# A change to a kernel

A Trainium2 kernel in raw Bass. Each change is traced through the code before it is run; then its result is given, and at the end why.

## The inputs

From the reference program:

~~~python
D_MODEL = 1024
BATCH = 1
SEQ = 256
DEPTH = 1
D_MIX = D_MODEL
D_LRU = D_MIX // 2
N_LRU_BLOCKS = 8
LRU_BLOCK = D_LRU // N_LRU_BLOCKS
CONV_WIDTH = 4
RG_C = 8.0
N_HEADS = 8
HEAD_DIM = (D_MIX - D_LRU) // N_HEADS
D_ATTN = N_HEADS * HEAD_DIM
ROT_DIM = HEAD_DIM // 4
ROPE_THETA = 500000.0
MOBA_BLOCK = 256
MOBA_TOPK = 3
Q_CHUNK = 8
MEM_LEN = 256
N_XHEADS = 4
XHEAD_DIM = D_MODEL // N_XHEADS
N_GROUPS = 4
EXPERTS_PER_GROUP = 8
N_EXPERTS = N_GROUPS * EXPERTS_PER_GROUP
EXPERT_TOPK = 2
D_FF_EXPERT = D_MODEL // 2
MOE_ROWS = 128
D_IN = 2 * D_LRU + 3 * D_ATTN
EPS = 1e-6
kernel_name = 'hymba_rglru_moba_hmoe_block'
~~~

The reference program's inputs, by name, type and shape:

~~~text
x: float32 [1, 256, 1024]
mem: float32 [1, 256, 1024]
norm_mix: float32 [1, 1024]
w_in: float32 [1, 1024, 2560]
conv_w: float32 [1, 4, 512]
conv_b: float32 [1, 512]
w_rg: float32 [1, 8, 64, 64]
b_rg: float32 [1, 512]
w_ig: float32 [1, 8, 64, 64]
b_ig: float32 [1, 512]
lru_lambda: float32 [1, 512]
norm_lru_out: float32 [1, 512]
norm_attn_out: float32 [1, 512]
w_out: float32 [1, 1024, 1024]
norm_cross: float32 [1, 1024]
norm_mem: float32 [1, 1024]
w_xq: float32 [1, 1024, 1024]
w_xkv: float32 [1, 1024, 2048]
w_xo: float32 [1, 1024, 1024]
norm_ffn: float32 [1, 1024]
w_router_group: float32 [1, 1024, 4]
b_router_group: float32 [1, 4]
w_router_expert: float32 [1, 1024, 32]
b_router_expert: float32 [1, 32]
w_gate_up: float32 [1, 32, 1024, 1024]
w_down: float32 [1, 32, 512, 1024]
norm_final: float32 [1024]
~~~

## The kernel

This version passes the check below. Parts that the changes do not touch are left out, as marked.

~~~python
from contextlib import ExitStack
import concourse.bass as bass
import numpy as np
from concourse import mybir
F32 = mybir.dt.float32
F32R = mybir.dt.float32r
I32 = mybir.dt.int32
U32 = mybir.dt.uint32
ALU = mybir.AluOpType
ACT = mybir.ActivationFunctionType
AX = mybir.AxisListType
P = 128
D = 1024
S = 256
NH = S // P
KC = D // P
DL = 512
CT = DL // P
CONV = 4
HEADS = 8
HD = 64
HALF_ROT = 8
# ... lines 23 to 25 left out
EXPERTS = 32
PER_GROUP = EXPERTS // GROUPS
FF = 512
EPS = 1e-6
UNIT = 4096
# ... lines 31 to 33 left out
BATCHES = EXPERTS // BATCH
# ... lines 35 to 38 left out
STREAM = ["x_lru", "q", "k", "v", "g_lru", "xk0", "xk1", "out_lru", "out_attn", "xv0",
          "xq0", "xq1", "xv1", "xo0", "xo1"]
BY_COLUMNS = {"x_lru", "g_lru", "xk0", "xk1", "xq0", "xq1"}
HALVES = 2 * len(STREAM)
HALF = UNIT // 2
RAW = 4
# ... lines 45 to 51 stand in the diff
for _name, _cols in (("norm_mix", KC), ("norm_mem", KC), ("norm_cross", KC), ("norm_ffn", KC),
                     ("norm_lru_out", CT), ("norm_attn_out", CT), ("conv_b", CT), ("b_rg", CT),
                     ("b_ig", CT), ("lru_lambda", CT), ("conv_w", CONV * CT)):
    PARAMS[_name] = (sum(n for _, n in PARAMS.values()), _cols)
N_PARAMS = sum(n for _, n in PARAMS.values())
# ... lines 57 to 66 stand in the diff
        a, n = CONSTS[name]
        t[:, a:a + n] = value
    i = np.arange(P)
    put("ident", np.eye(P))
    put("before", i[:, None] < i[None, :])
    put("causal", np.where(np.arange(S)[None, :] - P <= i[:, None], 0.0, -BIG))
    put("ones", 1.0)
    put("iota", np.arange(EXPERTS + 1)[None, :])
    rot = 2 * HALF_ROT
    inv_freq = np.float32(500000.0) ** (-np.arange(0, rot, 2, dtype=np.float32) / np.float32(rot))
# ... lines 77 to 83 stand in the diff
def lay_out_dense(inputs):
    def columns(name, a):
        return np.asarray(inputs[name])[0].reshape(KC, P, -1).transpose(1, 0, 2)[:, :, a:a + 512]
    source = {"x_lru": ("w_in", 0), "g_lru": ("w_in", 512), "q": ("w_in", 1024), "k": ("w_in", 1536), "v": ("w_in", 2048),
              "xk0": ("w_xkv", 0), "xk1": ("w_xkv", 512), "xv0": ("w_xkv", 1024), "xv1": ("w_xkv", 1536),
              "xq0": ("w_xq", 0), "xq1": ("w_xq", 512), "xo0": ("w_xo", 0), "xo1": ("w_xo", 512)}
    t = np.zeros((HALVES, P, HALF), np.float32)
    for m in range(HALVES):
        name, part = STREAM[m // 2], m % 2
# ... lines 93 to 99 left out
        t[m] = block.reshape(P, HALF)
    return t
def lay_out_experts(inputs):
    gate_up = np.asarray(inputs["w_gate_up"])[0].reshape(EXPERTS, 2, CT, P, 2 * FF).transpose(0, 3, 1, 2, 4)
    down = np.asarray(inputs["w_down"])[0].reshape(EXPERTS, CT, P, 2, 512).transpose(0, 2, 3, 1, 4)
    return np.concatenate([gate_up.reshape(EXPERTS, P, 2 * UNIT), down.reshape(EXPERTS, P, UNIT)], axis=2)
def lay_out_late(inputs):
    router = np.zeros((D, N_ROUTES), np.float32)
    bias = np.full((1, N_ROUTES), -BIG, np.float32)
    for name, a, n in (("group", 0, GROUPS), ("expert", EIGHT, EXPERTS)):
# ... lines 110 to 112 left out
    for n, name in enumerate(("w_rg", "w_ig")):
        w = np.asarray(inputs[name])[0]
        for b in range(w.shape[0]):
            r = HD * (b % 2)
            blocks[r:r + HD, n, b // 2, r:r + HD] = w[b]
    return np.concatenate([router.reshape(KC, P, N_ROUTES).transpose(1, 0, 2).reshape(P, -1),
                           np.broadcast_to(bias, (P, N_ROUTES)), blocks.reshape(P, -1)], axis=1)
# ... lines 120 to 127 stand in the diff
JOBS += [(f"gl{c}", 1) for c in range(2)]
JOBS += [("s0e", 1), ("s0o", 1)] + [(f"s1{c}", 1) for c in range(4)]
JOBS += [(f"xk{c}", 1) for c in range(4)]
JOBS += [(f"Tp{c}", 1) for c in range(6)]
JOBS += [(f"out{c}", 1) for c in (0, 1)] + [(f"pv{c}", 2) for c in range(2)]
JOBS += [(f"out{c}", 1) for c in (4, 5)] + [("ss", 1)] + [(f"out{c}", 1) for c in (2, 3, 6, 7)]
JOBS += [(f"Th{c}", 2) for c in (0, 1)] + [(f"xv{c}", 1) for c in (0, 1)] + [(f"Th{c}", 2) for c in (2, 3)]
JOBS += [(f"xq{c}", 1) for c in range(4)] + [("xv2", 1)]
JOBS += [(f"xs{c}", 2) for c in range(4)] + [("xv3", 1)]
JOBS += [(f"Txp{c}", 1) for c in range(4)]
JOBS += [(f"xpv{c}", 2) for c in range(4)]
JOBS += [(f"xo{c}", 1) for c in range(4)]
JOBS += [("Tf0", 1), ("Tf1", 1), ("Tf2", 1), ("route0", 1), ("rank0", 1), ("route1", 1), ("Tf3", 1), ("Tf4", 1), ("rank1", 1),
         ("over", 1)]
BANKS = 8
# ... lines 143 to 147 left out
_fills, _reads = [0] * BANKS, [0] * BANKS
for _n, (_name, _parts) in enumerate(JOBS):
    _b = LATE.get(_name, _n % BANKS)
    BANK_OF[_name], FREED_BEFORE[_name] = _b, _reads[_b]
    _fills[_b] += 1
    _reads[_b] += _parts
    FILLS[_name], FREED_AFTER[_name] = _fills[_b], _reads[_b]
READS_IN_A = list(_reads)
def block_kernel(nc, x, mem, dense, w_expert, norm_final, early, late, out):
    with ExitStack() as ctx:
        def sb(name, shape, dt=F32):
            return ctx.enter_context(nc.sbuf_tensor(name, shape, dt))[:]
        def sem(name):
            return ctx.enter_context(nc.semaphore(name))
        with (nc.sbuf_tensor("landing", [P, 2 * UNIT], F32) as landing,
              nc.sbuf_tensor("split_w", [P, 3 * UNIT], F32R) as split_w,
              nc.sbuf_tensor("split_act", [P, 2 * UNIT], F32R) as split_act,
              nc.sbuf_tensor("work", [P, 4 * UNIT], F32) as work):
            landing, split_w, split_act, work = landing[:], split_w[:], split_act[:], work[:]
        ring = sb("ring", [P, UNITS * UNIT])
        ctab = sb("ctab", [P, N_CONSTS + N_PARAMS])
        after_routing = sb("after_routing", [P, D])
        latetab = after_routing[:, 0:(KC + 1) * N_ROUTES]
        res = sb("res", [P, NH, D])
        xg = sb("xg", [P, KC, P])
        ybuf = sb("ybuf", [P, D])
        small = sb("small", [P, 9 * P])
        more_hidT = sb("more_hidT", [P, P])
        take, gtake = (small[:, a:a + NH * P].rearrange("p (h e s) -> p h e s", h=NH, e=BATCH) for a in (0, 2 * P))
        ntake = sb("ntake", [P, NH, P])
        give = small[:, 4 * P:6 * P]
        th, hid = (small[:, a:a + P] for a in (6 * P, 7 * P))
        hidTs = (small[:, 8 * P:9 * P], more_hidT)
        rankm_more = sb("rankm", [P, NH, EXPERTS + BATCH])
# ... lines 182 to 187 stand in the diff
        psum = ctx.enter_context(nc.psum_tensor("psum", [P, BANKS, 512], F32))[:]
        def unit(u):
            return ring[:, u * UNIT:(u + 1) * UNIT]
        def scratch(u, off, n):
# ... lines 192 to 194 left out
        def const(name):
            a, n = CONSTS[name]
            return ctab[:, a:a + n]
        def param(name, c=None):
            a, n = PARAMS[name][0] + N_CONSTS, PARAMS[name][1]
            return ctab[:, a:a + n] if c is None else ctab[:, a + c:a + c + 1]
        def bank(b):
            return psum[:, b, :]
        def pb(job):
            return bank(BANK_OF[job])
        ident, ones, iota = const("ident"), const("ones"), const("iota")
        cos = const("cos").rearrange("p (h r) -> p h r", h=NH)
        sin = const("sin").rearrange("p (h r) -> p h r", h=NH)
# ... lines 208 to 214 left out
        sqT = tiles(scratch(7, 1024, 2048), KC)
        PAD = S + CONV - 1
        xlp = tiles(scratch(8, 0, CT * PAD))
# ... lines 218 to 221 left out
        xkT = tiles(scratch(9, 0, 2048), KC)
# ... lines 223 to 228 left out
        xqT = tiles(scratch(10, 2048, 2048), KC)
        pTa = tiles(scratch(9, 2048, 2048), HEADS)
        pTb = tiles(scratch(8, 2064, 1024), HEADS)
        rope = scratch(10, 1024, 1024).rearrange("p (k n) -> p k n", k=4)
# ... lines 233 to 238 stand in the diff
        route_bias = latetab[:, KC * N_ROUTES:]
        def pair(src, off, c):
            return tuple(src[:, off + HALF * part:off + HALF * part + HALF].rearrange("p (c t) -> p c t", c=c)
                         for part in range(2))
        def slot(m, c):
            return pair(split_w, UNIT * (m % SLOTS_W), c)
        xs_ = pair(split_act, 0, KC)
        ys_ = xs_
        hs_ = xs_
        ms_ = pair(split_act, UNIT, KC)
        by_half = split_act[:, 0:UNIT].rearrange("p (h s c t) -> p s c h t", h=NH, s=2, c=KC)
        os_ = tuple(by_half[:, part] for part in range(2))
        def raw(m, c):
            return landing[:, HALF * (m % RAW):HALF * (m % RAW) + HALF].rearrange("p (c t) -> p c t", c=c)
        def chunks_of(m):
            return KC if STREAM[m // 2] in BY_COLUMNS else CT
        def rt(n, m=EXPERTS):
            return small[:, 256 + 64 * n:256 + 64 * n + NH * m].rearrange("p (h e) -> p h e", h=NH)
        logit = small[:, 640:720].rearrange("p (h e) -> p h e", h=NH)
# ... lines 258 to 260 left out
        def half_source(m):
            return dense[m].rearrange("p (c n) -> p c n", c=chunks_of(m))
        loaded = [[sem(f"loaded{u}_{side}") for side in range(2)] for u in range(UNITS)]
        whole_loaded = [sem(f"whole_loaded{j}") for j in range(BATCH)]
        filled = [sem(f"filled{b}") for b in range(BANKS)]
# ... lines 266 to 283 stand in the diff
        gelu_arg, gelu_tanh = sem("gelu_arg"), sem("gelu_tanh")
        ylru_ready, ylru_squared, ylru_hi, ylru_lo = sem("ylru_ready"), sem("ylru_squared"), sem("ylru_hi"), sem("ylru_lo")
        squares_added = sem("squares_added")
        rope_done = sem("rope_done")
# ... lines 288 to 313 left out
        ov_x = tiles(spare(9, 0, 2048), KC)
# ... lines 315 to 319 left out
        SUB, FINAL = 8, 12
# ... lines 321 to 327 left out
        def await_read(eng, job):
            eng.wait_ge(freed[BANK_OF[job]], FREED_AFTER[job])
        def await_first_read(eng, job):
            eng.wait_ge(freed[BANK_OF[job]], FREED_BEFORE[job] + 1)
        def await_split(eng, m):
            eng.wait_ge(w_lo, m + 1)
        def await_half_used(eng, m):
            if LAST_JOB[m]:
                await_fill(eng, LAST_JOB[m])
            else:
                eng.wait_ge(half_used, sum(j is None for j in LAST_JOB[:m + 1]))
        block = ctx.enter_context(nc.Block())
        @block.sync
        def _(sp):
            def load_expert(e, j, part, sides=range(2)):
                u = EXPERT_UNITS[j][part]
                for side in sides:
                    n = slice(HALF * side, HALF * side + HALF)
# ... lines 346 to 355 left out
                sp.dma_start(ring[:, u * UNIT:(u + 3) * UNIT], w_expert[e]).then_inc(whole_loaded[j], 16)
            def load_half(m):
                if m >= RAW:
                    await_split(sp, m - RAW)
# ... lines 360 to 374 stand in the diff
                if m == MIXER_DONE_AT:
                    await_fill(sp, "out7")
                    load_unit(7)
                    load_unit(8)
                load_half(m)
            await_split(sp, HALVES - 4)
# ... lines 381 to 388 left out
            await_split(sp, HALVES - 3)
# ... lines 390 to 393 left out
            for side in range(2):
                await_split(sp, HALVES - 2 + side)
# ... lines 396 to 438 left out
            with sp.If(over > 0):
                sp.wait_ge(scattered, 2 * NH * BATCHES)
                with sp.Fori(0, EXPERTS) as e:
# ... lines 442 to 448 left out
        def _(pe):
            mm, tr = nc.tensor.matmul, nc.tensor.transpose
            def begin(job):
                if FREED_BEFORE[job]:
                    pe.wait_ge(freed[BANK_OF[job]], FREED_BEFORE[job])
                return pb(job)
            def end(ins, job):
                ins.then_inc(filled[BANK_OF[job]], 1)
            def turn(prefix, src, cs=range(4)):
                for c in cs:
                    b = begin(f"{prefix}{c}")
                    for k in range(2):
                        for h in range(NH):
                            i = tr(b[:, 256 * k + P * h:256 * k + P * h + P],
                                   src[:, h, (2 * c + k) * P:(2 * c + k + 1) * P], ident)
                    end(i, f"{prefix}{c}")
            def channels(m, job, src, turned=None):
                await_split(pe, m)
                w = slot(m, KC)
                b = begin(job)
                for c in range(2):
# ... lines 470 to 477 stand in the diff
                end(i, job)
            def tokens_of(src, k, h):
                return src[:, k, h] if len(src.shape) == 4 else src[:, k, P * h:P * h + P]
            def tokens(m, jobs, src, k0, first=True, last=True, turned=None, halves=range(NH)):
                await_split(pe, m)
                w = slot(m, CT)
                for h in halves:
                    b = begin(jobs[h]) if first else pb(jobs[h])
                    for k in range(CT):
                        if turned and h == 0 and k % 2 == 0:
                            await_read(pe, f"{turned}{(k0 + k) // 2}")
                        for n, (t, a) in enumerate(((1, 0), (0, 1), (0, 0))):
                            i = mm(b, tokens_of(src[t], k0 + k, h), w[a][:, k, :],
                                   start=first and k == 0 and n == 0, stop=last and k == CT - 1 and n == 2)
                    if last:
                        end(i, jobs[h])
                if not last and halves[-1] == NH - 1:
                    i.then_inc(half_used, 1)
# ... lines 496 to 511 stand in the diff
            for n, gate in enumerate(("rg", "ig")):
                for c in range(2):
                    b = begin(f"{gate}{c}")
                    for k in range(2):
                        i = mm(b[:, 256 * k:256 * k + 256], bd[:, CT * n + 2 * c + k, :], xc[:, 2 * c + k, :],
                               start=True, stop=True)
                    end(i, f"{gate}{c}")
            tokens_whole(6, ["v0", "v1"], xs_)
            pe.wait_ge(rope_done, 1)
            turn("Tqk", qk)
            channels(8, "gl0", xs_)
            channels(9, "gl1", xs_)
            for c in range(4):
                await_read(pe, f"Tqk{c}")
            def score(n, tok, keys, out_ap):
                r = slice(HD * (n % 2), HD * (n % 2) + HD)
                return mm(out_ap, qkT[r, n // 2, tok], qkT[r, CT + n // 2, keys], start=True, stop=True)
            for job in ("s0e", "s0o"):
                begin(job)
            for n in range(HEADS):
                job = ("s0e", "s0o")[n % 2]
                i = score(n, slice(0, P), slice(0, P), pb(job)[:, P * (n // 2):P * (n // 2) + P])
                if n >= HEADS - 2:
                    end(i, job)
            for c in range(4):
                begin(f"s1{c}")
            for n in range(HEADS):
                job, k = f"s1{2 * (n // 4) + n % 2}", n // 2 % 2
                i = score(n, slice(P, S), slice(0, S), pb(job)[:, 256 * k:256 * k + 256])
                if k:
                    end(i, job)
# ... lines 543 to 704 left out
            def scatter(g, cb, halves):
                pe.wait_ge(y_act, 2 * BATCH * g + (2 * BATCH + cb - 1))
                pe.wait_ge(y_dve, 2 * BATCH * g + (2 * BATCH + cb - 1))
                for h in halves:
                    mm(bank(ACC_BANKS[2 * h + cb]), give[:, P * h:P * h + P], ybuf[:, 512 * cb:512 * cb + 512],
                       start=False, stop=True, skip_group_check=True).then_inc(scattered, 1)
# ... lines 711 to 757 left out
            def turn_hidden(g, j):
                pe.wait_ge(hid_ready, BATCH * g + (j + 1))
                tr(bank(HY)[:, 256:256 + P], hid, ident).then_inc(hid_turned, 1)
# ... lines 761 to 820 left out
            await_y(2 * (EXPERTS - 2))
            turn_hidden(g, 2)
            gate_up(g, 3, 2)
            pe.wait_ge(hidT_ready, EXPERTS - 1)
            turn_hidden(g, 3)
            turn_over(4)
            pe.wait_ge(hidT_ready, EXPERTS)
# ... lines 828 to 830 left out
            await_y(2 * (EXPERTS - 1) - 1)
# ... lines 832 to 839 left out
            with pe.If(over > 0):
# ... lines 841 to 848 left out
                mm(bank(GATHER)[0:1, 0:1], ident[0:1, 0:1], ident[0:1, 0:1], start=True, stop=True).then_inc(ov_added, 1)
# ... lines 850 to 874 left out
        def _(act):
            steps = [0]
            def link(ins):
                steps[0] += 1
                ins.then_inc(act_step, 1)
                act.wait_ge(act_step, steps[0])
            def copy(dst, src, scale=1.0, bias=0.0):
                return nc.scalar.activation(dst, src, ACT.Identity, scale=scale, bias=bias)
            def release(ins, job):
                ins.then_inc(freed[BANK_OF[job]], 1)
            def split_hi(m):
                act.wait_ge(raw_loaded[m % RAW], 16 * (m // RAW + 1))
                if m >= SLOTS_W:
                    await_half_used(act, m - SLOTS_W)
                copy(slot(m, chunks_of(m))[0], raw(m, chunks_of(m))).then_inc(w_hi, 1)
            def sum_squares(src, stage, halves=range(NH)):
                for h in halves:
                    col = SS + 2 * (stage - 1) + h
                    nc.scalar.activation(sq, src[:, h], ACT.Square, accum_out=stat[:, col:col + 1]
                                         ).then_inc(sumsq, 1)
                    act.wait_ge(sumsq, 2 * (stage - 1) + h + 1)
            def scale_half(stage, src, dst):
                act.wait_ge(rstd, stage)
                col = RS + 2 * (stage - 1) + 1
                copy(dst[:, 1], src[:, 1], stat[:, col:col + 1]).then_inc(normed_act, 1)
            def turned_hi(prefix, dst, gain, cs=range(4)):
                for c in cs:
                    await_fill(act, f"{prefix}{c}")
                    for k in range(2):
                        i = copy(dst[0][:, 2 * c + k], pb(f"{prefix}{c}")[:, 256 * k:256 * k + 256],
                                 param(gain, 2 * c + k))
                    release(i, f"{prefix}{c}")
            def plain(job, dst, c=2):
                await_fill(act, job)
                src = pb(job)
                if c == (2, NH):
                    src = src.rearrange("p (c h t) -> p c h t", c=2, h=NH)
# ... lines 912 to 933 stand in the diff
            split_hi(6)
            for h in range(NH):
                plain(f"q{h}", qk[:, h, 0:512], None)
            split_hi(7)
            split_hi(8)
            for h in range(NH):
                plain(f"k{h}", qk[:, h, 512:], None)
            act.wait_ge(lru_params, 1)
            for n, (gate, dst) in enumerate((("rg", gate_r), ("ig", gate_i))):
                for c in range(2):
                    await_fill(act, f"{gate}{c}")
                    for k in range(2):
                        t = 2 * c + k
                        release(nc.scalar.activation(dst[:, t], pb(f"{gate}{c}")[:, 256 * k:256 * k + 256], ACT.Tanh,
                                                     scale=0.5, bias=lru[:, 4 * n + t:4 * n + t + 1]), f"{gate}{c}")
            for c in range(2):
                await_read(act, f"rg{c}")
            for t in range(CT):
                i = nc.scalar.activation(decay[:, t], gate_r[:, t], ACT.Exp, scale=lru[:, 28 + t:29 + t],
                                         bias=lru[:, 28 + t:29 + t])
            i.then_inc(decay_ready, 1)
            for t in range(CT):
                i = nc.scalar.activation(gate_r[:, t], gate_r[:, t], ACT.Tanh, scale=lru[:, 8 + t:9 + t],
                                         bias=lru[:, 8 + t:9 + t])
# ... lines 958 to 960 left out
            split_hi(9)
            split_hi(10)
            for h in range(NH):
                plain(f"v{h}", v[:, h], None)
# ... lines 965 to 1063 left out
            def hidden(g, j):
# ... lines 1065 to 1068 left out
                if j == 0:
                    act.wait_ge(turned, g + 1)
                    copy(give, bank(HY)[:, 0:S]).then_inc(give_ready, 1)
                act.wait_ge(hid_turned, n)
                copy(hidTs[j % 2], bank(HY)[:, 256:256 + P]).then_inc(hidT_ready, 1)
# ... lines 1074 to 1094 left out
            with act.If(over > 0):
                with act.Fori(0, EXPERTS) as e:
                    for h in range(NH):
                        n = NH * e + (h + 1)
                        act.wait_ge(ov_gu, n)
                        nc.scalar.activation(ov_th, bank(4), ACT.Tanh, scale=0.5).then_inc(ov_tanh, 1)
                        act.wait_ge(ov_hidT_done, n)
                        copy(ov_ht, bank(HY)).then_inc(ov_hidT, 1)
                act.wait_ge(ov_added, NH * EXPERTS + 1)
            for cb in range(2):
                for h in range(NH):
                    act.wait_ge(scattered, 2 * NH * (BATCHES - 1) + 2 * cb + h + 1)
                    col = SS + FINAL + 2 * cb + h
                    nc.scalar.activation(final_squares[:, 0:512], bank(ACC_BANKS[2 * h + cb]), ACT.Square,
                                         accum_out=stat[:, col:col + 1]).then_inc(final_sq, 1)
                    act.wait_ge(final_sq, 2 * cb + h + 1)
            for h in range(NH):
                act.wait_ge(final_gain, h + 1)
                act.wait_ge(final_rstd, h + 1)
                copy(fin[:, h, 0:512], fin[:, h, 0:512], stat[:, RS + FINAL + h:RS + FINAL + h + 1]).then_inc(final_act, 1)
            act.wait_ge(final_act, 2)
            act.wait_ge(final_dve, 2)
# ... lines 1117 to 1135 stand in the diff
            nc.gpsimd.tensor_tensor(gate_r, gx, gx, ALU.mult).then_inc(pool_step, 1)
            pool.wait_ge(pool_step, 1)
            nc.gpsimd.tensor_scalar(gate_r, gate_r, GELU_CUBE, 1.0, ALU.mult, ALU.add).then_inc(pool_step, 1)
            pool.wait_ge(pool_step, 2)
            nc.gpsimd.tensor_tensor(gate_r, gate_r, gx, ALU.mult).then_inc(gelu_arg, 1)
            for part in range(2):
# ... lines 1142 to 1144 left out
                else:
                    pool.wait_ge(ylru_squared, 1)
                t = CT * part
                nc.gpsimd.tensor_tensor(sqT[:, t:t + 2], sqT[:, t:t + 2], sqT[:, t + 2:t + 4], ALU.add).then_inc(pool_step, 1)
# ... lines 1149 to 1155 stand in the diff
                pool.wait_ge(meansq, 4 + h)
                power(6 + h, 1, rstd)
            for h in range(NH):
                pool.wait_ge(final_ms, h + 1)
                power(FINAL + h, 1, final_rstd)
        @block.vector
        def _(dve):
            steps = [0]
            V = nc.vector
            def link(ins):
                steps[0] += 1
                ins.then_inc(dve_step, 1)
                dve.wait_ge(dve_step, steps[0])
            def release(ins, job):
                ins.then_inc(freed[BANK_OF[job]], 1)
            def mean(col, n, width):
                return V.tensor_scalar(stat[:, MS + col:MS + col + n], stat[:, SS + col:SS + col + n],
                                       1.0 / width, EPS, ALU.mult, ALU.add)
            def split_lo(m):
                dve.wait_ge(w_hi, m + 1)
                hi, lo = slot(m, chunks_of(m))
                V.tensor_tensor(lo, raw(m, chunks_of(m)), hi.bitcast(F32), ALU.subtract).then_inc(w_lo, 1)
            def mean_squares(stage):
                dve.wait_ge(sumsq, 2 * stage)
                mean(2 * (stage - 1), 2, D).then_inc(meansq, 1)
            def scale_half(stage, src, dst):
                dve.wait_ge(rstd, stage)
                col = RS + 2 * (stage - 1)
                V.tensor_scalar(dst[:, 0], src[:, 0], stat[:, col:col + 1], None, ALU.mult).then_inc(normed_dve, 1)
            def rest(dst, src, gain, hi):
                return V.scalar_tensor_tensor(dst, src, gain, hi.bitcast(F32), ALU.mult, ALU.subtract)
            def turned_lo(prefix, dst, gain, cs=range(4)):
                for c in cs:
                    await_first_read(dve, f"{prefix}{c}")
                    for k in range(2):
                        t = 2 * c + k
                        i = rest(dst[1][:, t], pb(f"{prefix}{c}")[:, 256 * k:256 * k + 256], param(gain, t), dst[0][:, t])
                    release(i, f"{prefix}{c}")
            def plain(job, dst, c=2):
                await_fill(dve, job)
                src = pb(job).rearrange("p (c t) -> p c t", c=c) if c else pb(job)
# ... lines 1197 to 1232 stand in the diff
            dve.wait_ge(zeroed, 1)
            conv_w, _ = PARAMS["conv_w"]
            conv_w += N_CONSTS
            for w in range(CONV):
                for t in range(CT):
                    tap = ctab[:, conv_w + CT * w + t:conv_w + CT * w + t + 1]
                    src = xlp[:, t, w:w + S]
                    if w == 0:
                        i = V.tensor_scalar(xc[:, t], src, tap, param("conv_b", t), ALU.mult, ALU.add)
                    else:
                        i = V.scalar_tensor_tensor(xc[:, t], src, tap, xc[:, t], ALU.mult, ALU.add)
                if w < CONV - 1:
                    link(i)
            i.then_inc(conv_done, 1)
            split_lo(5)
# ... lines 1248 to 1253 stand in the diff
            for h in range(NH):
                heads = qk[:, h].rearrange("p (n d) -> p n d", n=2 * HEADS)
                x1, x2 = heads[:, :, 0:HALF_ROT], heads[:, :, HALF_ROT:2 * HALF_ROT]
                shape = [P, 2 * HEADS, HALF_ROT]
                c_, s_ = cos[:, h].unsqueeze(1).to_broadcast(shape), sin[:, h].unsqueeze(1).to_broadcast(shape)
# ... lines 1259 to 1263 left out
                V.tensor_tensor(x1, t[0], t[1], ALU.subtract)
                i = V.tensor_tensor(x2, t[2], t[3], ALU.add)
# ... lines 1266 to 1268 left out
            link(V.scalar_tensor_tensor(gate_i, gate_i, 1.0, xc, ALU.add, ALU.mult))
            split_lo(8)
            split_lo(9)
            dve.wait_ge(decay_ready, 1)
            dve.wait_ge(root_ready, 1)
            link(V.scalar_tensor_tensor(root, decay, 1.0, root, ALU.add, ALU.mult))
            link(V.tensor_tensor(root, root, gate_i, ALU.mult))
            for c in (1, 3):
                plain(f"Tqk{c}", qkT[:, 2 * c:2 * c + 2])
            split_lo(10)
            split_lo(11)
            for t in range(CT):
                i = V.tensor_tensor_scan(xc[:, t], decay[:, t], root[:, t], 0.0, ALU.mult, ALU.add)
# ... lines 1282 to 1302 left out
            def normalize(h, p):
                dve.wait_ge(sexp, h + 1)
                link(V.reciprocal(soft[:, 16 + 8 * h:24 + 8 * h], soft[:, 16 + 8 * h:24 + 8 * h]))
# ... lines 1306 to 1309 left out
            split_lo(14)
            plain("xk1", xkT[:, 2:4])
            dve.wait_ge(scanned, 1)
            dve.wait_ge(gelu_tanh, 1)
            link(V.scalar_tensor_tensor(gate_i, gate_i, 1.0, gx, ALU.add, ALU.mult))
# ... lines 1315 to 1317 left out
            for t in range(CT):
                i = rest(ys_[1][:, t], ylru[:, t], param("norm_lru_out", t), ys_[0][:, t])
            i.then_inc(ylru_lo, 1)
            plain("xk3", xkT[:, 6:8])
            for c in (1, 3):
                plain(f"Tp{c}", pTa[:, 2 * c:2 * c + 2])
            plain("Tp5", pTb[:, 4:8], 4)
            split_lo(15)
            split_lo(16)
            for c in range(2):
                await_first_read(dve, f"pv{c}")
                for k in range(2):
                    t = CT + 2 * c + k
                    i = rest(ys_[1][:, t], pb(f"pv{c}")[:, 256 * k:256 * k + 256], param("norm_attn_out", 2 * c + k),
                             ys_[0][:, t])
                release(i, f"pv{c}")
# ... lines 1334 to 1341 stand in the diff
                    if part:
                        await_read(dve, f"out{4 * cb + h}")
                    o = res[:, h, 512 * cb:512 * cb + 512]
                    col = RS + SUB + 2 * part + h
                    release(V.scalar_tensor_tensor(o, pb(job), stat[:, col:col + 1], o, ALU.mult, ALU.add), job)
            add_out(0, 0)
            add_out(1, 0)
            split_lo(18)
            add_out(0, 1)
            split_lo(19)
            add_out(1, 1)
            turned_lo("Th", hs_, "norm_cross", (0, 1))
            split_lo(20)
            split_lo(21)
            turned_lo("Th", hs_, "norm_cross", (2, 3))
            mean_squares(3)
            split_lo(22)
            dve.wait_ge(rstd, 3)
            V.tensor_scalar(soft[:, 48:50], stat[:, RS + 4:RS + 6], XHD ** -0.5, None, ALU.mult).then_inc(xscale, 1)
            plain("xv1", xv[:, 1, 0:512], None)
            split_lo(23)
            split_lo(24)
            plain("xq1", xqT[:, 2:4])
            split_lo(25)
            plain("xq3", xqT[:, 6:8])
            split_lo(26)
# ... lines 1368 to 1377 left out
            for h in range(NH):
# ... lines 1379 to 1382 left out
                V.tensor_tensor(xp[:, h], xp[:, h], r.unsqueeze(2).to_broadcast([P, XH, S]), ALU.mult).then_inc(xnorm, 1)
# ... lines 1384 to 1402 left out
            def late_mean(h):
# ... lines 1404 to 1406 left out
                V.scalar_tensor_tensor(stat[:, ms:ms + 1], stat[:, ss + 1:ss + 2], 1.0 / D, stat[:, ms:ms + 1],
                                       ALU.mult, ALU.add).then_inc(meansq, 1)
            def take_logits(h):
                dve.wait_ge(rstd, 4 + h)
# ... lines 1411 to 1435 left out
            def choose(h):
# ... lines 1437 to 1448 left out
                V.tensor_tensor(picked[:, h], pick12[:, h, 0], pick12[:, h, 1], ALU.add).then_inc(chosen, 1)
                V.tensor_tensor(rt(8, GROUPS)[:, h], g_logit[:, 0:GROUPS], g_best[:, h, 0:1].to_broadcast([P, GROUPS]), ALU.subtract
                                ).then_inc(group_arg, 1)
                V.tensor_tensor(less[:, h:h + 1], best[:, h, 1:2], best[:, h, 0:1], ALU.subtract).then_inc(expert_arg, 1)
# ... lines 1453 to 1519 left out
            def hidden(g, j):
# ... lines 1521 to 1523 left out
                V.scalar_tensor_tensor(th, th, 1.0, half[:, 0:P], ALU.add, ALU.mult).then_inc(gu_half, 1)
# ... lines 1525 to 1553 left out
            with dve.If(many > 0):
# ... lines 1555 to 1567 left out
                with dve.Fori(0, EXPERTS) as e:
                    for h in range(NH):
                        n = NH * e + (h + 1)
                        dve.wait_ge(ov_tanh, n)
                        V.scalar_tensor_tensor(ov_th, ov_th, 1.0, bank(4), ALU.add, ALU.mult).then_inc(ov_half, 1)
                        dve.wait_ge(ov_half, n)
                        V.scalar_tensor_tensor(ov_h, ov_th, 0.5, bank(5), ALU.mult, ALU.mult).then_inc(ov_hid, 1)
# ... lines 1575 to 1579 left out
                dve.wait_ge(ov_added, NH * EXPERTS + 1)
# ... lines 1581 to 1588 left out
            for h in range(NH):
                dve.wait_ge(final_sq, 3 + h)
                col = MS + FINAL + h
                V.scalar_tensor_tensor(stat[:, col:col + 1], stat[:, SS + FINAL + 2 + h:SS + FINAL + 3 + h], 1.0 / D,
                                       stat[:, col:col + 1], ALU.mult, ALU.add).then_inc(final_ms, 1)
# ... lines 1594 to 1614 left out
~~~

## The check

Each version is built for the chip and then run in the instruction-level simulator with its race detector on. The run must end, and the outputs must be finite and agree with the reference within bounds. A version can fail by a data race, a semaphore race, a deadlock, NaN or inf, wrong values, a read of memory that it has not written, or a refusal by the build. The simulator fills memory that was never written with NaN and refuses most reads of bytes that still belong to an earlier tile. The race detector takes semaphore waits and drains, with what follows from them, as order. Queue order serves between TensorE's matmuls and transposes, except in the row-tile case below; on another engine it does not order a compute instruction's write after an earlier compute instruction's read, whatever the distance. It also counts as data races, when nothing orders them, two engines on one PSUM bank and 32-partition quadrant, reads included; two matmuls from different row tiles of one tiling mode into one bank and quadrant; and two Pool instructions in which different Q7 cores both read or both write the same 16 partitions, the cores being counted from each operand's start partition. A wait on an engine's compute instruction covers its earlier compute instructions. Most reads of SBUF or PSUM bytes last written under another tensor's name are refused, padding included.

## Change 1, to the kernel above

~~~diff
--- before.py
+++ after.py
@@ -45,7 +45,7 @@
 UNIT_11_AT = 14
 MIXER_DONE_AT = 24
 SLOTS_W = 3
-LAST_JOB = ["xl0", "xl1", None, "q1", None, "k1", None, "v1", "gl0", "gl1", "xk0", "xk1", "xk2", "xk3",
+LAST_JOB = [None, "xl1", None, "q1", None, "k1", None, "v1", "gl0", "gl1", "xk0", "xk1", "xk2", "xk3",
             "out1", "out5", "out3", "out7", None, "xv1", "xq0", "xq1", "xq2", "xq3", None, "xv3",
             None, "xo1", None, "xo3"]
 PARAMS = {}
@@ -57,10 +57,11 @@
 EIGHT = 8
 N_ROUTES = EIGHT + EXPERTS
 CONSTS = {}
-for _name, _cols in (("ident", P), ("before", P), ("causal", S), ("ones", P), ("iota", EXPERTS + 1),
-                     ("cos", NH * HALF_ROT), ("sin", NH * HALF_ROT), ("power", 4)):
+for _name, _cols in (("before", P), ("causal", S), ("ones", P), ("iota", EXPERTS + 1),
+                     ("cos", NH * HALF_ROT), ("sin", NH * HALF_ROT), ("ident", P)):
     CONSTS[_name] = (sum(n for _, n in CONSTS.values()), _cols)
 N_CONSTS = sum(n for _, n in CONSTS.values())
+FIRST = CONSTS["ident"][0]
 def constants():
     t = np.zeros((P, N_CONSTS), np.float32)
     def put(name, value):
@@ -77,7 +78,6 @@
     angle = np.arange(S, dtype=np.float32)[:, None] * inv_freq[None, :].astype(np.float32)
     for name, f in (("cos", np.cos), ("sin", np.sin)):
         put(name, f(angle).astype(np.float32).reshape(NH, P, HALF_ROT).transpose(1, 0, 2).reshape(P, -1))
-    put("power", -0.5)
     return t
 def lay_out_params(inputs):
     return np.concatenate([np.asarray(inputs[name]).reshape(n, P) for name, (_, n) in PARAMS.items()]).T
@@ -120,8 +120,9 @@
 JOBS = []
 JOBS += [(f"Tx{c}", 2) for c in range(4)]
 JOBS += [(f"xl{c}", 1) for c in range(2)]
+JOBS += [(f"q{h}", 1) for h in range(2)]
 JOBS += [(f"Tm{c}", 2) for c in range(4)]
-JOBS += [(f"q{h}", 1) for h in range(2)] + [(f"k{h}", 1) for h in range(2)]
+JOBS += [(f"k{h}", 1) for h in range(2)]
 JOBS += [(f"rg{c}", 2) for c in range(2)] + [(f"ig{c}", 2) for c in range(2)]
 JOBS += [(f"v{h}", 1) for h in range(2)]
 JOBS += [(f"Tqk{c}", 1) for c in range(4)]
@@ -182,6 +183,7 @@
         rankm = rankm_more[:, :, 0:EXPERTS]
         gates = sb("gates", [P, NH, EXPERTS])
         stat = sb("stat", [P, 64])
+        exponent = sb("exponent", [P, 4])
         soft = sb("soft", [P, 64])
         lru = sb("lru", [P, 32])
         flag = sb("flag", [P, 1], I32)
@@ -233,6 +235,7 @@
         xp = scratch(9, 2048, 2048).rearrange("p (h n k) -> p h n k", h=NH, n=XH)
         xpT = scratch(9, 0, 2048).rearrange("p (m n q) -> p m n q", m=NH, n=XH)
         sq = small[:, 0:D]
+        warm = small[:, D:D + P]
         xT = [tiles(t) for t in (xg.rearrange("p c t -> p (c t)"), ybuf)]
         bd = tiles(ybuf, 2 * CT)
         router = latetab[:, 0:KC * N_ROUTES].rearrange("p (c n) -> p c n", c=KC)
@@ -266,18 +269,21 @@
         freed = [sem(f"freed{b}") for b in range(BANKS)]
         raw_loaded = [sem(f"raw_loaded{r}") for r in range(RAW)]
         w_hi, w_lo = sem("w_hi"), sem("w_lo")
-        w_lo_first = sem("w_lo_first")
+        raw_first, w_hi_first, w_lo_first = sem("raw_first"), sem("w_hi_first"), sem("w_lo_first")
+        first_loaded, warm_ready, exponent_ready = sem("first_loaded"), sem("warm_ready"), sem("exponent_ready")
         half_used = sem("half_used")
         x_loaded = [sem(f"x_loaded{h}") for h in range(NH)]
         mem_loaded, early_loaded = sem("mem_loaded"), sem("early_loaded")
         router_loaded, bd_loaded = sem("router_loaded"), sem("bd_loaded")
         zeroed = sem("zeroed")
         dve_step, act_step, pool_step = sem("dve_step"), sem("act_step"), sem("pool_step")
+        const_step = sem("const_step")
         sumsq, meansq, rstd = sem("sumsq"), sem("meansq"), sem("rstd")
         late_sumsq = sem("late_sumsq")
         sub_rstd = sem("sub_rstd")
         normed_act, normed_dve = sem("normed_act"), sem("normed_dve")
         conv_done = sem("conv_done")
+        lambda_rec = sem("lambda_rec")
         lambda_abs, lambda_exp, lru_params = sem("lambda_abs"), sem("lambda_exp"), sem("lru_params")
         decay_ready, t2_ready, root_ready = sem("decay_ready"), sem("t2_ready"), sem("root_ready")
         scanned = sem("scanned")
@@ -360,15 +366,15 @@
                 sp.dma_start(raw(m, chunks_of(m)), half_source(m)).then_inc(raw_loaded[m % RAW], 16)
             for h in range(NH):
                 sp.dma_start(res[:, h], x_in[:, h]).then_inc(x_loaded[h], 16)
-            sp.dma_start(ctab, early).then_inc(early_loaded, 16)
-            load_half(0)
+            sp.dma_start(landing[:, 0:HALF // 2], dense[0][:, 0:HALF // 2]).then_inc(raw_first, 16)
+            sp.dma_start(landing[:, HALF // 2:HALF], dense[0][:, HALF // 2:]).then_inc(raw_loaded[0], 16)
             load_half(1)
+            load_half(2)
+            sp.dma_start(ctab[:, 0:FIRST], early[:, 0:FIRST]).then_inc(early_loaded, 16)
             sp.dma_start(memraw, mem_in).then_inc(mem_loaded, 16)
-            load_half(2)
+            load_half(3)
             sp.dma_start(bd.rearrange("p c n -> p (c n)"), late[:, (KC + 1) * N_ROUTES:]).then_inc(bd_loaded, 16)
-            load_half(3)
             sp.dma_start(latetab, late[:, 0:(KC + 1) * N_ROUTES]).then_inc(router_loaded, 16)
-            sp.wait_ge(w_lo_first, 1)
             for m in range(4, HALVES):
                 if m == UNIT_11_AT:
                     load_unit(11)
@@ -470,8 +476,6 @@
                     for k in range(KC):
                         if turned and c == 0 and k % 2 == 0:
                             await_read(pe, f"{turned}{k // 2}")
-                        if m == 0 and c == 0 and k == CT:
-                            pe.wait_ge(w_lo_first, 1)
                         for n, (a, t) in enumerate(((1, 0), (0, 1), (0, 0))):
                             i = mm(b[:, 256 * c:256 * c + 256], w[a][:, k, P * c:P * c + P], src[t][:, k, :],
                                    start=k == 0 and n == 0, stop=k == KC - 1 and n == 2)
@@ -496,16 +500,35 @@
             def tokens_whole(m, jobs, src, turned=None):
                 tokens(m, jobs, src, 0, last=False, turned=turned)
                 tokens(m + 1, jobs, src, CT, first=False, turned=turned)
-            pe.wait_ge(early_loaded, 16)
+            pe.wait_ge(warm_ready, 1)
+            for _ in range(20):
+                mm(bank(BANKS - 1)[:, 0:P], warm, warm, start=True, stop=True, skip_group_check=True)
+            pe.wait_ge(first_loaded, 16)
             pe.wait_ge(normed_act, 1)
             pe.wait_ge(normed_dve, 1)
             turn("Tx", xtok)
-            channels(0, "xl0", xs_, "Tx")
-            channels(1, "xl1", xs_)
+            for c in range(2):
+                begin(f"xl{c}")
+            pe.wait_ge(w_lo_first, 1)
+            for m, k0 in ((0, 0), (0, CT), (1, 0)):
+                w = slot(m, KC)
+                if m or k0:
+                    await_split(pe, m)
+                for c in range(2):
+                    for k in range(k0, KC if m else k0 + CT):
+                        if m == 0 and c == 0 and k % 2 == 0:
+                            await_read(pe, f"Tx{k // 2}")
+                        for n, (a, t) in enumerate(((1, 0), (0, 1), (0, 0))):
+                            i = mm(pb(f"xl{c}")[:, 256 * m:256 * m + 256], w[a][:, k, P * c:P * c + P], xs_[t][:, k, :],
+                                   start=k == 0 and n == 0, stop=k == KC - 1 and n == 2)
+                    if m:
+                        end(i, f"xl{c}")
+                if m == 0 and k0:
+                    i.then_inc(half_used, 1)
+            tokens_whole(2, ["q0", "q1"], xs_)
             pe.wait_ge(normed_act, 2)
             pe.wait_ge(normed_dve, 2)
             turn("Tm", memraw)
-            tokens_whole(2, ["q0", "q1"], xs_)
             tokens_whole(4, ["k0", "k1"], xs_)
             pe.wait_ge(bd_loaded, 16)
             pe.wait_ge(conv_done, 1)
@@ -912,22 +935,28 @@
                 elif c:
                     src = src.rearrange("p (c t) -> p c t", c=c)
                 release(copy(dst, src), job)
+            nc.scalar.dma_start(ctab[:, FIRST:], early[:, FIRST:]).then_inc(first_loaded, 16)
             for h in range(NH):
                 act.wait_ge(x_loaded[h], 16)
                 sum_squares(res, 1, (h,))
             scale_half(1, res, xtok)
-            split_hi(0)
-            act.wait_ge(early_loaded, 16)
-            turned_hi("Tx", xs_, "norm_mix")
+            hi = slot(0, KC)[0]
+            act.wait_ge(raw_first, 16)
+            copy(hi[:, 0:CT], raw(0, KC)[:, 0:CT]).then_inc(w_hi_first, 1)
+            act.wait_ge(first_loaded, 16)
+            turned_hi("Tx", xs_, "norm_mix", (0, 1))
+            act.wait_ge(raw_loaded[0], 16)
+            copy(hi[:, CT:], raw(0, KC)[:, CT:]).then_inc(w_hi, 1)
+            turned_hi("Tx", xs_, "norm_mix", (2, 3))
             split_hi(1)
             act.wait_ge(lambda_abs, 1)
             nc.scalar.activation(lru[:, 12:16], lru[:, 12:16], ACT.Exp, scale=-1.0).then_inc(lambda_exp, 1)
             split_hi(2)
+            split_hi(3)
             act.wait_ge(mem_loaded, 16)
             sum_squares(memraw, 2)
             scale_half(2, memraw, memraw)
-            split_hi(3)
-            plain("xl0", xlp[:, 0:2, CONV - 1:])
+            plain("xl0", xlp[:, 0::2, CONV - 1:])
             split_hi(4)
             split_hi(5)
             turned_hi("Tm", ms_, "norm_mem")
@@ -1117,19 +1146,42 @@
             nc.scalar.dma_start(out_d[:, 1], fin[:, 1]).then_inc(stored, 16)
         @block.gpsimd
         def _(pool):
+            nc.gpsimd.memset(warm, 0.0).then_inc(warm_ready, 1)
+            nc.gpsimd.memset(exponent, -0.5).then_inc(exponent_ready, 1)
             nc.gpsimd.memset(xlp[:, :, 0:CONV - 1], 0.0).then_inc(zeroed, 1)
-            pool.wait_ge(early_loaded, 16)
+            pool.wait_ge(exponent_ready, 1)
             def power(col, n, done):
                 nc.gpsimd.tensor_tensor(stat[:, RS + col:RS + col + n], stat[:, MS + col:MS + col + n],
-                                        const("power")[:, 0:n], ALU.pow).then_inc(done, 1)
-            for stage in (1, 2):
-                pool.wait_ge(meansq, stage)
-                power(2 * (stage - 1), 2, rstd)
-                if stage == 1:
-                    pool.wait_ge(w_hi, 1)
-                    hi, lo = slot(0, KC)
-                    nc.gpsimd.tensor_tensor(lo[:, CT:], raw(0, KC)[:, CT:], hi[:, CT:].bitcast(F32), ALU.subtract
-                                            ).then_inc(w_lo_first, 1)
+                                        exponent[:, 0:n], ALU.pow).then_inc(done, 1)
+            G = nc.gpsimd
+            steps = [0]
+            def link(ins):
+                steps[0] += 1
+                ins.then_inc(const_step, 1)
+                pool.wait_ge(const_step, steps[0])
+            z, s, s2, ser = lru[:, 12:16], lru[:, 16:20], lru[:, 20:24], lru[:, 24:28]
+            pool.wait_ge(meansq, 1)
+            power(0, 2, rstd)
+            pool.wait_ge(first_loaded, 16)
+            link(G.tensor_scalar(s2, param("lru_lambda"), -1.0, 0.0, ALU.mult, ALU.max))
+            link(G.tensor_tensor(z, s2, s2, ALU.add))
+            G.tensor_tensor(z, z, param("lru_lambda"), ALU.add).then_inc(lambda_abs, 1)
+            pool.wait_ge(meansq, 2)
+            power(2, 2, rstd)
+            pool.wait_ge(lambda_rec, 1)
+            link(G.tensor_tensor(s, z, s, ALU.mult))
+            link(G.tensor_tensor(z, s, s, ALU.mult))
+            link(G.tensor_scalar(ser, z, 1.0 / 17, 1.0 / 15, ALU.mult, ALU.add))
+            for odd in (13, 11, 9, 7, 5, 3, 1):
+                link(G.tensor_tensor(ser, ser, z, ALU.mult))
+                link(G.tensor_scalar(ser, ser, 1.0 / odd, None, ALU.add))
+            link(G.tensor_tensor(ser, ser, s, ALU.mult))
+            link(G.tensor_scalar(ser, ser, 2.0, None, ALU.mult))
+            link(G.tensor_tensor(s, ser, s2, ALU.add))
+            link(G.tensor_scalar(lru[:, 8:12], s, 8.0 / 4, None, ALU.mult))
+            link(G.tensor_scalar(lru[:, 28:32], s, -8.0 / 2, None, ALU.mult))
+            link(G.tensor_scalar(lru[:, 0:4], param("b_rg"), 0.5, None, ALU.mult))
+            G.tensor_scalar(lru[:, 4:8], param("b_ig"), 0.5, None, ALU.mult).then_inc(lru_params, 1)
             pool.wait_ge(root_ready, 1)
             for c in range(2):
                 await_read(pool, f"gl{c}")
@@ -1149,7 +1201,8 @@
                 pool.wait_ge(pool_step, 3 + part)
                 nc.gpsimd.tensor_tensor(sqT[:, t], sqT[:, t], sqT[:, t + 1], ALU.add).then_inc(squares_added, 1)
             await_read(pool, "ss")
-            power(SUB, 4, sub_rstd)
+            for part in range(2):
+                power(SUB + 2 * part, 2, sub_rstd)
             pool.wait_ge(meansq, 3)
             power(4, 2, rstd)
             for h in range(NH):
@@ -1197,36 +1250,23 @@
                 release(V.tensor_copy(dst, src), job)
             mean_squares(1)
             scale_half(1, res, xtok)
+            dve.wait_ge(w_hi_first, 1)
+            hi, lo = slot(0, KC)
+            V.tensor_tensor(lo[:, 0:CT], raw(0, KC)[:, 0:CT], hi[:, 0:CT].bitcast(F32), ALU.subtract).then_inc(w_lo_first, 1)
+            dve.wait_ge(first_loaded, 16)
+            turned_lo("Tx", xs_, "norm_mix", (0, 1))
             dve.wait_ge(w_hi, 1)
-            hi, lo = slot(0, KC)
-            V.tensor_tensor(lo[:, 0:CT], raw(0, KC)[:, 0:CT], hi[:, 0:CT].bitcast(F32), ALU.subtract).then_inc(w_lo, 1)
-            dve.wait_ge(early_loaded, 16)
-            turned_lo("Tx", xs_, "norm_mix")
+            V.tensor_tensor(lo[:, CT:], raw(0, KC)[:, CT:], hi[:, CT:].bitcast(F32), ALU.subtract).then_inc(w_lo, 1)
+            turned_lo("Tx", xs_, "norm_mix", (2, 3))
             split_lo(1)
-            V.scalar_tensor_tensor(lru[:, 12:16], param("lru_lambda"), -1.0, param("lru_lambda"), ALU.mult, ALU.max
-                                   ).then_inc(lambda_abs, 1)
             split_lo(2)
+            split_lo(3)
             mean_squares(2)
             scale_half(2, memraw, memraw)
             dve.wait_ge(lambda_exp, 1)
-            z, s, s2, ser = lru[:, 12:16], lru[:, 16:20], lru[:, 20:24], lru[:, 24:28]
-            link(V.tensor_scalar(s, z, 2.0, None, ALU.add))
-            link(V.reciprocal(s, s))
-            link(V.tensor_tensor(s, s, z, ALU.mult))
-            link(V.tensor_tensor(s2, s, s, ALU.mult))
-            link(V.tensor_scalar(ser, s2, 1.0 / 17, 1.0 / 15, ALU.mult, ALU.add))
-            for odd in (13, 11, 9, 7, 5, 3, 1):
-                link(V.tensor_tensor(ser, ser, s2, ALU.mult))
-                link(V.tensor_scalar(ser, ser, 1.0 / odd, None, ALU.add))
-            link(V.tensor_tensor(ser, ser, s, ALU.mult))
-            link(V.tensor_scalar(s2, param("lru_lambda"), -1.0, 0.0, ALU.mult, ALU.max))
-            link(V.scalar_tensor_tensor(s, ser, 2.0, s2, ALU.mult, ALU.add))
-            link(V.tensor_scalar(lru[:, 8:12], s, 8.0 / 4, None, ALU.mult))
-            link(V.tensor_scalar(lru[:, 28:32], s, -8.0 / 2, None, ALU.mult))
-            link(V.tensor_scalar(lru[:, 0:4], param("b_rg"), 0.5, None, ALU.mult))
-            V.tensor_scalar(lru[:, 4:8], param("b_ig"), 0.5, None, ALU.mult).then_inc(lru_params, 1)
-            split_lo(3)
-            plain("xl1", xlp[:, 2:4, CONV - 1:])
+            link(V.tensor_scalar(lru[:, 16:20], lru[:, 12:16], 2.0, None, ALU.add))
+            V.reciprocal(lru[:, 16:20], lru[:, 16:20]).then_inc(lambda_rec, 1)
+            plain("xl1", xlp[:, 1::2, CONV - 1:])
             split_lo(4)
             await_read(dve, "xl0")
             await_read(dve, "xl1")
@@ -1248,6 +1288,7 @@
             turned_lo("Tm", ms_, "norm_mem")
             split_lo(6)
             split_lo(7)
+            dve.wait_ge(early_loaded, 16)
             for name in ("q", "k"):
                 for h in range(NH):
                     await_read(dve, f"{name}{h}")
@@ -1334,8 +1375,8 @@
             await_fill(dve, "ss")
             release(V.tensor_scalar(stat[:, MS + SUB:MS + SUB + 4], pb("ss")[:, 0:4], 1.0 / DL, EPS, ALU.mult, ALU.add), "ss")
             split_lo(17)
-            dve.wait_ge(sub_rstd, 1)
             def add_out(cb, part):
+                dve.wait_ge(sub_rstd, part + 1)
                 for h in range(NH):
                     job = f"out{4 * cb + 2 * part + h}"
                     await_fill(dve, job)
~~~

### Trace

1. The diff, in order.
- `LAST_JOB[0]` goes from `"xl0"` to None, so half 0 is now counted by `half_used`.
- `CONSTS` is reordered, `power` is dropped, and `FIRST` is the offset of `ident`.
- `JOBS` puts q0 and q1 before Tm, which moves PSUM banks.
- New names: `exponent` [P,4], `warm` = `small[:, 1024:1152]`, and seven semaphores.
- SP loads half 0 in two DMAs and `ctab[:, 0:FIRST]` later; its wait on `w_lo_first` goes.
- PE gains 20 warm matmuls into bank 7, interleaved xl groups, and q before Tm.
- ACT loads `ctab[:, FIRST:]`, splits half 0 in two parts, and runs split_hi(3) earlier.
- Pool takes over the `lru` series; `sub_rstd` is raised twice.
- DVE loses the series, splits half 0 in two, and waits `early_loaded` before rope.

2. Table offsets. before is 0..128, causal 128..384, ones 384..512, iota 512..545, cos 545..561, sin 561..577, ident 577..705. `FIRST` is 577, so ident and every parameter arrive with `first_loaded`. PE waits it before the Tx transposes, ACT before `turned_hi`, DVE before `turned_lo`, Pool before `param("lru_lambda")`. Does any reader of columns 0..577 lack a wait? DVE waits `early_loaded` before rope's cos and sin. PE waits `rope_done`, so its later use of ones follows, and consumers of Tqk or scores follow PE. Users in left-out lines cannot be checked one by one, but the attention and routing stages sit behind that chain.

3. Banks. Tx0-3 take 0-3, xl0 and xl1 take 4 and 5, q0 and q1 take 6 and 7, Tm0-3 take 0-3, k0 and k1 take 4 and 5, rg takes 6 and 7. Tm0 waits `freed[0]` >= 2, both Tx0 reads; k0 waits `freed[4]` >= 1, ACT's xl0 read; k1 waits DVE's xl1 read; rg0 waits q0. The counters come from the same list, and from k onwards the positions equal the old ones.

4. Warm matmuls. `warm` is zeroed by Pool and PE waits `warm_ready`. It shares bytes with `hidTs[0]`, under the same tensor `small`; `sq` covers columns 0..1024 only. The later ACT write to `hidTs[0]` follows PE increments that cover the warm reads. Bank 7's next use is q1, also TensorE, whose first matmul has start=True, and nothing reads the warm result. Both operands are float32 SBUF and the output is 128 columns, which is legal.

5. Half 0 arriving. HALF // 2 is 1024 = 4 chunks of 256, which is `raw(0, KC)[:, 0:CT]`. ACT waits `raw_first` for chunks 0-3 and `raw_loaded[0]` >= 16 for 4-7. DVE writes `lo[:, 0:CT]` after `w_hi_first` and `lo[:, CT:]` after `w_hi` >= 1. Can load_half(4) overwrite `landing` too soon now that the SP wait is gone? It waits `w_lo` >= 1, raised by DVE's second subtraction, which covers the first, and through `w_hi` ACT's reads. Pool no longer reads `raw`, so the removed wait has no remaining purpose. For m=4 `raw_loaded[0]` must be 32, two increments of 16 on that semaphore, which agrees.

6. The xl loop. Trip (0,0) does k 0..3 of c=0 in bank 4, then c=1 in bank 5, after `w_lo_first`. Trip (0,4) waits `w_lo` >= 1 and does k 4..7, stop at k=7. Trip (1,0) waits `w_lo` >= 2, does k 0..7 into columns 256:512, and ends xl0 and xl1. Does the start at m=1 damage m=0? The Trainium skill's PSUM page says `first_mm` clears bits over the bank but keeps data, and an open group alone would lose its sum. The m=0 group in that bank is complete at k=7 before m=1 starts, and the two c values use different banks. The sums stand.

7. Channel order. Half m holds 256 columns, so c of m is tile 2m+c. Old xl0 held tiles 0,1; now xl0 holds 0 and 2, xl1 holds 1 and 3. The copies go to `xlp[:, 0::2, 3:]` and `xlp[:, 1::2, 3:]`, which match; the zeroed pad columns 0..2 are disjoint.

8. `half_used`. The increment at m=0, k0=4 is 1, from the last matmul of c=1; tokens m=2 gives 2, m=4 gives 3, m=6 gives 4. split_hi(3) needs count of None in `LAST_JOB[:1]` = 1; split_hi(5) needs 2; split_hi(7) needs 3. split_hi(4) waits the fill of xl1, which ends half 1. All agree.

9. A cycle? ACT: split_hi(1), `lambda_abs` (Pool, after `meansq` 1 and `first_loaded`), split_hi(2), split_hi(3) (PE's half 0), memraw squares. DVE: split_lo(3), mean_squares(2), scale_half(2) waiting Pool's `rstd` 2, which follows only `lambda_abs` and `meansq` 2. Then DVE waits `lambda_exp`, raises `lambda_rec`, and Pool proceeds. PE's q needs `w_lo` 4, its Tm needs both second normalisations. ACT reaches split_hi(6) after Tm and waits q1, filled earlier. PE's k waits xl0 and xl1 being read, which ACT and DVE do earlier. split_hi(8) waits k1, needing `w_lo` 6 from DVE's split_lo(5), after conv. `conv_done` needs only xl. No cycle appears.

10. Pool's series. s2 = max(-x, 0); z = 2*s2 + x = |x|, raised as `lambda_abs`. ACT's in-place Exp follows, then DVE's z + 2 linked before the reciprocal, then `lambda_rec`. Pool's wait covers DVE's reads of z and, through `lambda_exp`, ACT's write. s = z*s, z = s*s, and the odd terms 13..1 match the old ones; s2 is kept to the end and s = 2*ser + s2 as before. Each dependent Pool step waits on `const_step`, a fresh semaphore with its own count. The operands are SBUF, never PSUM, on one partition range, so each Q7 core meets only its own partitions. ACT's gate reads wait `lru_params`, which covers the earlier Pool writes.

11. `exponent` is set to -0.5 and waited by `exponent_ready`; power uses at most 2 of its 4 columns. `sub_rstd` rises after columns 8,9 and again after 10,11. `add_out` waits part+1 and reads 8 + 2*part + h, so each read follows its increment. The new tile is 16 bytes per partition and `ctab` shrinks by 16.

12. The riskiest new access is the second start in banks 4 and 5 at m=1, closed by `stop=k == KC - 1` reached for m=0 first; next is `landing` reuse, closed by `await_split`. No fault is found, so the forecast is that it passes, with residual doubt on left-out readers of the reordered constants.

Verdict before the run: it passes the check (chance of passing: 86 in 100).

### Result

The version passed the check. It also gave the right result on a Trainium2 chip.

## Why change 1 passed

A near version failed with a data race:

~~~text
RaceCondition: Single-core race (core 0)
READ(ctab) without proper synchronization with prior op WRITE(ctab) that updates first_loaded to 16, but this READ only waited on first_loaded >= 0. The prior op is SDMA packets on HWDGE queue of Activation (qActDynamicHW) engines 0,1,2,3,4,5,6,7,8,9,10,11,12,13,14,15 (#0 on engine 0).
Prior Instruction I-3197 : ACT DMACopy out=[dt.float32@ctab_set+577:[[777, 128], [1, 200]]] in=[dt.float32@in_early_set+577:[[777, 128], [1, 200]]] queue=qActDynamicHW mode=Copy oob_is_err=True cce_op=AluOpType.bypass single_packet=False ant_dge_precooked=True  update:S[first_loaded]+=16
[cut]
~~~

From that version to this one:

~~~diff
--- before.py
+++ after.py
@@ -1163,5 +1163,5 @@
             pool.wait_ge(meansq, 1)
             power(0, 2, rstd)
-            pool.wait_ge(early_loaded, 16)
+            pool.wait_ge(first_loaded, 16)
             link(G.tensor_scalar(s2, param("lru_lambda"), -1.0, 0.0, ALU.mult, ALU.max))
             link(G.tensor_tensor(z, s2, s2, ALU.add))
~~~

The easiest place to break is the split of `ctab` into two loads with separate semaphores. SP's DMA of `ctab[:, 0:FIRST]` raises `early_loaded`. ACT's DMA of `ctab[:, FIRST:]` raises `first_loaded`. `FIRST` is 577, so `ident` and all parameters, `lru_lambda` among them, come with the second load.

Pool now takes over the series and reads `param("lru_lambda")`, so it needs `pool.wait_ge(first_loaded, 16)`. The near version has `early_loaded` there, which says nothing about ACT's DMA. Its message names a write of `ctab_set+577`, 200 columns, raising `first_loaded` to 16, and a READ that "only waited on first_loaded >= 0". The message is cut before the reader; that wait is the only differing line, so the reader is likely Pool's `tensor_scalar` on `param("lru_lambda")`.

The rule comes from the message, and the Trainium skill's DMA page agrees: a transfer is known to have landed once the full count of its completion semaphore has arrived. The near version on a chip: not run.

The trace in hindsight. The forecast was right. Step 2 decided it: it put `ident` and the parameters behind `first_loaded` and found Pool waiting on it before `param("lru_lambda")`, the line the near version lacks. Step 12 ranked the second start in banks 4 and 5 and `landing` reuse as riskier and did not name this wait.

One false step: step 9, "`conv_done` needs only xl"; DVE also executes `dve.wait_ge(zeroed, 1)` first. Pool raises `zeroed` near its start, so the conclusion of no cycle stands.

Step 2 left open the readers of the reordered constants in left-out lines; the pass settles that doubt for the check, and the correct chip result showed no fault there.

To carry over. When one table load is split into two DMAs with separate semaphores, and work on the table moves to another engine, work out which columns each read touches and check that its engine waits on the semaphore of the DMA that brings those columns, or on a signal that another engine raises after such a wait.
